# A change to a kernel

A Trainium2 kernel in raw Bass. Each change is traced through the code before it is run; then its result is given, and at the end why.

## The inputs

From the reference program:

~~~python
D_MODEL = 1024
BATCH = 1
SEQ = 512
DEPTH = 2
HEAD_DIM = 64
SB_HEADS = 8
SWA_HEADS = 8
SWA_KV_HEADS = 2
SWA_GROUP = SWA_HEADS // SWA_KV_HEADS
WINDOW = 128
BLOCK = 128
D_FF = 4 * D_MODEL
ROPE_THETA = 10000.0
EPS = 1e-6
NEG = -1e30
SB_W = SB_HEADS * HEAD_DIM
SWA_Q_W = SWA_HEADS * HEAD_DIM
SWA_KV_W = SWA_KV_HEADS * HEAD_DIM
MIX_W = SB_W + SWA_Q_W
IN_W = 3 * SB_W + SWA_Q_W + 2 * SWA_KV_W
kernel_name = "hybrid_stickbreak_swa_sink_block"
_drawn_inputs = setup_inputs
def setup_inputs(seed: int = 0) -> dict:
    key = jax.random.key(seed)
    ks = jax.random.split(key, 12)
    f32 = jnp.float32
    x = jax.random.normal(ks[0], (BATCH, SEQ, D_MODEL), f32)
    positions = jnp.arange(SEQ, dtype=jnp.int32)
    attn_norm = 1.0 + 0.02 * jax.random.normal(ks[1], (DEPTH, D_MODEL), f32)
    w_in = jax.random.normal(ks[2], (DEPTH, D_MODEL, IN_W), f32) * D_MODEL ** -0.5
    sb_norm = 1.0 + 0.02 * jax.random.normal(ks[3], (DEPTH, SB_W), f32)
    swa_norm = 1.0 + 0.02 * jax.random.normal(ks[4], (DEPTH, SWA_Q_W), f32)
    sinks = 0.5 * jax.random.normal(ks[5], (DEPTH, SWA_HEADS), f32)
    w_out = jax.random.normal(ks[6], (DEPTH, MIX_W, D_MODEL), f32) * MIX_W ** -0.5
    mlp_norm = 1.0 + 0.02 * jax.random.normal(ks[7], (DEPTH, D_MODEL), f32)
    w_up = jax.random.normal(ks[8], (DEPTH, D_MODEL, D_FF), f32) * D_MODEL ** -0.5
    w_down = jax.random.normal(ks[9], (DEPTH, D_FF, D_MODEL), f32) * D_FF ** -0.5
    final_norm = 1.0 + 0.02 * jax.random.normal(ks[10], (D_MODEL,), f32)
    return {"x": x, "positions": positions, "attn_norm": attn_norm, "w_in": w_in,
            "sb_norm": sb_norm, "swa_norm": swa_norm, "sinks": sinks, "w_out": w_out,
            "mlp_norm": mlp_norm, "w_up": w_up, "w_down": w_down, "final_norm": final_norm}
def setup_inputs(seed=0):
    import zlib
    import numpy as np
    out = dict(_drawn_inputs(seed))
    spreads = {}
    factors = {'sb_norm': 4.692,
     'swa_norm': 4.351,
     'sinks': 6.128,
     'mlp_norm': 2.934,
     'final_norm': 2.931}
    for name, (base, spread) in spreads.items():
        noise = np.random.default_rng([zlib.crc32(name.encode()), seed]).standard_normal(out[name].shape)
        drawn = base * np.exp(spread * noise) if base else spread * noise
        out[name] = jnp.asarray(drawn.astype(out[name].dtype))
    for name, factor in factors.items():
        out[name] = (out[name] * factor).astype(out[name].dtype)
    return out
~~~

## The kernel

This version passes the check below. Parts that the changes do not touch are left out, as marked.

~~~python
from contextlib import ExitStack
import numpy as np
import concourse.bass as bass
from concourse import mybir
F32 = mybir.dt.float32
F32R = mybir.dt.float32r
I32 = mybir.dt.int32
ALU = mybir.AluOpType
ACT = mybir.ActivationFunctionType
AX = mybir.AxisListType
P = 128
DM = 1024
T = 512
DEPTH = 2
DH = 64
SB_HEADS, SWA_HEADS, KV_HEADS = 8, 8, 2
SB_W, SWA_W = SB_HEADS * DH, SWA_HEADS * DH
PAIRS = SB_HEADS // 2
D_FF = 4 * DM
EPS = 1e-6
NEG = -1e30
THETA = 10000.0
KC = DM // P
NB = T // P
SCALE = DH ** -0.5
IN_TILES = 18
OUT_PACKS = KC // 2
QUARTERS = 4
SWA_OUT, SB_OUT = IN_TILES, IN_TILES + OUT_PACKS
MLP_AT = IN_TILES + 2 * OUT_PACKS
PACKS = MLP_AT + QUARTERS * 2 * KC
SPLIT_SLOTS = 4
RAW_SLOTS = 2
AHEAD = SPLIT_SLOTS - 1
GAINS = KC + KC + KC
SWA_TILE = IN_TILES
SB_TILE = SWA_TILE + KC
MLP_TILE = SB_TILE + KC
DENSE = MLP_TILE + QUARTERS * 2 * KC
PAIR_TILES = lambda p: [("sbq", p), ("sbk", p), ("sbv", p)]
TILES = (PAIR_TILES(0)
          + [("swk", 0), ("swq", 0), ("swq", 1), ("sbq", 1), ("sbk", 1), ("swv", 0), ("sbv", 1), ("sbq", 2), ("sbk", 2), ("swq", 2), ("swq", 3), ("sbv", 2)] + PAIR_TILES(3))
TILE_OF = {kind: t for t, kind in enumerate(TILES)}
COLUMN_BLOCK = {"sbq": 0, "sbk": 4, "sbv": 8, "swq": 12, "swk": 16, "swv": 17}
Z_AT = {0: 0, 1: 512, 3: 896, 2: 1024}
Z_LEN = {j: T - P * j for j in range(NB)}
Z_ALL = sum(Z_LEN.values())
ORDER = """
# ... lines 49 to 65 left out
STEPS = [(word.rstrip("0123456789"), int(word.lstrip("ABCDEFGHKLMNOPQRSTUVWX"))) for word in ORDER.split()]
def numbered(*kinds):
    return {s: n for n, s in enumerate(x for x in STEPS if x[0] in kinds)}
W_USE = numbered("WS", "WT", "NA", "NW", "NS")
W_NORM = {"attention": W_USE["NA", 0], "swa": W_USE["NW", 0], "sb": W_USE["NS", 0], "mlp": len(W_USE)}
W_USES = len(W_USE) + 1
O_USE = numbered("BA", "WA")
O_USES = len(O_USE)
TH_USE, TL_USE, VL_USE = numbered("TH"), numbered("TL"), numbered("VL")
QK_TILES, V_TILES = len(TH_USE), len(VL_USE)
VT_USE, RE_USE = numbered("VT"), numbered("RE")
ROPE_TILES = len(RE_USE)
ROPE_LAST = max(RE_USE, key=RE_USE.get)[1]
SCALED = numbered("TE", "RA")
SWA_STEPS = SWA_HEADS // 4 * NB
SWA_CHUNKS = SWA_HEADS // 2
NORMS = {"attention": 0, "swa": 1, "sb": 2, "mlp": 3}
assert W_NORM["attention"] < W_NORM["swa"] < W_NORM["sb"]
CREDIT = SPLIT_SLOTS
SPLIT_AT = {0: MLP_AT - 1, 6: MLP_AT, 7: MLP_AT + 1}
ADDS = KC - 1
TWO_PI = 2 * np.pi
ROUND = 1.5 * 2.0 ** 23
PI_BELOW = 3.1415925
def pieces(value, bits, n):
    out = []
    for _ in range(n):
        unit = 2.0 ** (np.floor(np.log2(abs(value))) - bits + 1)
        out.append(float(np.round(value / unit) * unit))
        value -= out[-1]
    return out
TWO_PI_PARTS = pieces(TWO_PI, 12, 3)
def slot_of(p):
    return (p if p < MLP_AT else p + 2) % SPLIT_SLOTS
def last_tile(p):
    if p < 0:
        return p
    if p < IN_TILES:
        return p
    if p < MLP_AT:
        return SWA_TILE + 2 * (p - SWA_OUT) + 1
    return MLP_TILE + p - MLP_AT
def free_after(p):
    if p >= MLP_AT + AHEAD:
        return MLP_TILE + p - SPLIT_SLOTS - MLP_AT
    return last_tile(max(q for q in range(p - 1, p - 3 * SPLIT_SLOTS, -1)
                         if slot_of(q if q >= 0 else q + PACKS) == slot_of(p)))
def build(nc, x_in, positions, weights, gains_in, sinks_in, inv_freq_in, out):
    with ExitStack() as ctx:
        def sb(name, shape, dtype=F32):
            return ctx.enter_context(nc.sbuf_tensor(name, shape, dtype))
        def sem(name):
            return ctx.enter_context(nc.semaphore(name))
        Z3 = ctx.enter_context(nc.psum_tensor("Z", [P, 3, T], F32))
        O = ctx.enter_context(nc.psum_tensor("O", [P, T], F32))
        D = ctx.enter_context(nc.psum_tensor("D", [P, 2, T], F32))
        W = ctx.enter_context(nc.psum_tensor("W", [P, 2, T], F32))
        Z = Z3[:, :, :].rearrange("p a b -> p (a b)")
        x = sb("x", [P, KC, T])
        xa = sb("xa", [P, 2, KC, T], F32R)
        xm = sb("xm", [P, 2, KC, T], F32R)
        stage = sb("stage", [P, 2 * PAIRS * T + 4 * Z_ALL], F32R)
        raw = sb("raw", [P, RAW_SLOTS, KC, P])
        w = sb("w", [P, SPLIT_SLOTS, 2, KC, P], F32R)
        work = sb("work", [P, 2, Z_ALL])
        ksw = sb("ksw", [P, 2, T], F32R)
        vsw = sb("vsw", [P, NB, KV_HEADS, 2 * DH], F32R)
        probs = sb("probs", [P, 4, 2 * P])
        pt = sb("pt", [P, 2, 2, T], F32R)
        o = sb("o", [P, 2, T])
        cos = sb("cos", [P, T])
        sin = sb("sin", [P, T])
        kf = sb("kf", [P, 2, T])
        turned = sb("turned", [P, T])
        osw = sb("osw", [P, SWA_CHUNKS, T])
        sin_r = sb("sin_r", [P, T])
        rms_a = sb("rms_a", [P, T])
        rms_w = sb("rms_w", [P, T])
        acc = sb("acc", [P, 2, T])
        other = sb("other", [P, T])
        ident_r = sb("ident_r", [P, P], F32R)
        minus_tri = sb("minus_tri", [P, P], F32R)
        minus_one = sb("minus_one", [P, P], F32R)
        band = sb("band", [P, 2 * P], F32R)
        gains = sb("gains", [P, GAINS * DEPTH + KC])
        sinks = sb("sinks", [P, DEPTH * SWA_HEADS])
        gain = sb("gain", [P, GAINS + KC])
        neg_sink = sb("neg_sink", [P, SWA_HEADS])
        inv_freq = sb("inv_freq", [P, 1])
        small = sb("small", [P, 6, 4])
        flat_m = xm[:, :, :, :].rearrange("p h c t -> p (h c t)")
        qk = flat_m[:, 0:8 * T].rearrange("p (s f t) -> p s f t", s=2, f=4)
        vst = flat_m[:, 8 * T:12 * T].rearrange("p (s j a d) -> p s j a d", s=2, j=NB, a=2)
        qsw = flat_m[:, 12 * T:16 * T].rearrange("p (j f t) -> p j f t", j=2, f=2)
        mix_sb = xa[:, :, 0:PAIRS, :]
        mix_swa = stage[:, 0:2 * PAIRS * T].rearrange("p (h c t) -> p h c t", h=2, c=PAIRS)
        sp_at = 2 * PAIRS * T
        sp = stage[:, sp_at:sp_at + 2 * Z_ALL].rearrange("p (h k) -> p h k", h=2)
        at = stage[:, sp_at + 2 * Z_ALL:].rearrange("p (h k) -> p h k", h=2)
        u = stage[:, 0:2 * KC * T].rearrange("p (h c t) -> p h c t", h=2, c=KC)
        ident = ident_r[:, :].bitcast(F32)
        flat_probs = probs[:, :, :].rearrange("p a b -> p (a b)")
        strict = band[:, 0:P]
        rms2 = flat_probs[:, 0:T]
        sq = [flat_probs[:, T:2 * T], rms_w[:, :]]
        sq_start = [acc[:, 0, :], rms_w[:, :], flat_probs[:, 0:T], flat_probs[:, T:2 * T],
                    acc[:, 1, :], other[:, :], o[:, 1, :], kf[:, 1, :]]
        relu = [o[:, 0, :], o[:, 1, :]]
        w_scores = W[:, :, :].rearrange("p b (i k) -> p (b i) k", i=2)
        d_heads = D[:, :, :].rearrange("p b (m d) -> p b m d", d=DH)
        def v_part(kind, j, f):
            heads = vsw[:, :, :, :] if kind == "swv" else vst[:, j % 2]
            return heads.rearrange("p j a d -> p (j a) d")[:, :, f * DH:(f + 1) * DH]
        def qk_part(kind, j, f):
            return {"swk": ksw[:, f], "swq": qsw[:, j % 2, f], "sbq": qk[:, j % 2, f],
                    "sbk": qk[:, j % 2, 2 + f]}[kind]
        work0, work1 = work[:, 0, 0:T], work[:, 0, T:2 * T]
        cos_r = rms_w[:, :]
        sq_w = turned[:, :].rearrange("p (s i t) -> p s i t", s=2, i=2)
        scratch = {"swa": (flat_probs[:, 0:T], flat_probs[:, T:2 * T])}
        posi = other[:, :].bitcast(I32)
        raw_in = [sem(f"raw_in{i}") for i in range(RAW_SLOTS)]
        x_loaded = [sem(f"x_loaded{i}") for i in range(KC // 2)]
        positions_loaded, sinks_loaded, gains_loaded, out_stored = map(sem, (
            "positions_loaded", "sinks_loaded", "gains_loaded", "out_stored"))
        tile_done, vt_done, w_full, z_full, zx_full, o_full = map(sem, (
            "tile_done", "vt_done", "w_full", "z_full", "zx_full", "o_full"))
        turned_in = sem("turned_in")
        (w_hi, kf_hi, v_hi, sb_ln, sb_hi, z_drained, sb_ahi, swa_exp, pt_hi, o_moved, n_exp, mw_hi, mb_hi, x_hi,
         sq_full, mlp_relu, mlp_hi, trig, kf_moved, swa_sq) = map(sem, (
             "w_hi", "kf_hi", "v_hi", "sb_ln", "sb_hi", "z_drained", "sb_ahi", "swa_exp", "pt_hi", "o_moved",
             "n_exp", "mw_hi", "mb_hi", "x_hi", "sq_full", "mlp_relu", "mlp_hi", "trig", "kf_moved", "swa_sq"))
        (d_drained, scaled, qk_ready, v_ready, w_drained, sb_sp, sb_split, swa_max, swa_rcp, pt_ready,
         o_drained, swa_o, sb_o, mw_norm, mw_ready, mb_ready, x_full, xa_ready, xm_ready, mlp_sq, u_ready, angle,
         start_summed, y_ready, sin_ready) = map(sem, (
             "d_drained", "scaled", "qk_ready", "v_ready", "w_drained", "sb_sp", "sb_split",
             "swa_max", "swa_rcp", "pt_ready", "o_drained", "swa_o", "sb_o", "mw_norm", "mw_ready", "mb_ready",
             "x_full", "xa_ready", "xm_ready", "mlp_sq", "u_ready", "angle",
# ... lines 204 to 216 left out
            def load(at, n):
                sp_.wait_ge(w_ready, at + n + 1)
                sp_.dma_start(raw[:, n % RAW_SLOTS], weights[bass.ds(at + n + RAW_SLOTS, 1)].rearrange(
                    "a p k -> p (a k)")).then_inc(raw_in[n % RAW_SLOTS], 16)
# ... lines 221 to 244 left out
        def _(pe):
            def products(p, bank, rhs, chunks, at0, first, last, ready=None):
                slot = slot_of(p)
                for i, c in enumerate(chunks):
                    if ready is not None:
                        ready(c)
                    k, start, stop = at0 + i, first and i == 0, last and i == len(chunks) - 1
                    pe.matmul(bank, w[:, slot, 0, k], rhs[:, 0, c], start=start, stop=False)
                    pe.matmul(bank, w[:, slot, 0, k], rhs[:, 1, c], start=False, stop=False)
                    mm = pe.matmul(bank, w[:, slot, 1, k], rhs[:, 0, c], start=False, stop=stop)
                return mm
            def take(l, p, tile, q=0):
                pe.wait_ge(w_ready, l * PACKS + q * 2 * KC + p + 1)
                pe.wait_ge(d_drained, l * DENSE + q * 2 * KC + tile + 1)
            def norm(l, which, ready_sem, ready):
                pe.wait_ge(ready_sem, ready)
                pe.wait_ge(w_drained, l * W_USES + W_NORM[which] + 1)
                pe.matmul(W[:, 0, :], minus_one[:, :].bitcast(F32), acc[:, 1 if which == "sb" else 0, :], start=True, stop=True
                          ).then_inc(w_full, 1)
            pe.sem_inc(tile_done, CREDIT)
            with pe.Fori(0, DEPTH) as l:
                for step, n in STEPS:
                    if step == "T":
                        def ready(i):
                            pe.wait_ge(xa_ready, l * KC + i + 1)
                        take(l, n, n)
                        products(n, D[:, n % 2], xa, range(KC // 2), 0, True, False, ready if n == 0 else None)
                    elif step == "U":
                        def ready(i):
                            pe.wait_ge(xa_ready, l * KC + i + 1)
                        products(n, D[:, n % 2], xa, range(KC // 2, KC), KC // 2, False, True,
                                 ready if n == 0 else None).then_inc(tile_done, 1)
                    elif step == "NA":
                        pe.wait_ge(masks, 5)
# ... lines 279 to 288 left out
                    elif step == "WS":
                        pair, b = divmod(n, NB)
                        pe.wait_ge(w_drained, l * W_USES + W_USE[step, n] + 1)
                        if b == 0:
                            pe.wait_ge(qk_ready, l * QK_TILES + 1 + max(
                                TL_USE["TL", TILE_OF["swq", 2 * pair + 1]], TL_USE["TL", TILE_OF["swk", 0]]))
                        k0, at0 = (b - 1, 0) if b else (0, P)
# ... lines 296 to 305 left out
                    elif step == "WT":
                        b = n % NB
                        pe.wait_ge(swa_p, l * SWA_STEPS + n + 1)
                        pe.wait_ge(w_drained, l * W_USES + W_USE[step, n] + 1)
                        for kb in (0, 1) if b else (1,):
                            for i in range(4):
                                mm = pe.transpose(W[:, kb, i * P:(i + 1) * P], probs[:, i, kb * P:(kb + 1) * P], ident)
                        mm.then_inc(w_full, 1)
                    elif step == "WA":
                        b = n % NB
                        pe.wait_ge(pt_ready, l * SWA_STEPS + n + 1)
                        pe.wait_ge(o_drained, l * O_USES + O_USE[step, n] + 1)
                        if n == 0:
                            pe.wait_ge(v_ready, l * V_TILES + VL_USE["VL", TILE_OF["swv", 0]] + 1)
                        kbs = (0, 1) if b else (1,)
                        for g in range(KV_HEADS):
                            heads = slice(g * 2 * P, (g + 1) * 2 * P)
                            for kb in kbs:
                                for f in range(2):
                                    mm = pe.matmul(O[:, heads], vsw[:, b - 1 + kb, g, :], pt[:, f, kb, heads],
                                                   start=kb == kbs[0] and f == 0, stop=kb == 1 and f == 1)
                        mm.then_inc(o_full, 1)
                    elif step == "BS":
                        par, half = n // 2 % 2, slice(n % 2 * DH, n % 2 * DH + DH)
                        pe.wait_ge(z_drained, l * SB_HEADS + n + 1)
                        if n % 2 == 0:
                            pe.wait_ge(qk_ready, l * QK_TILES + 1 + max(
                                TL_USE["TL", TILE_OF["sbk", n // 2]], TL_USE["TL", TILE_OF["sbq", n // 2]]))
                        for j in (0, 1, 3, 2):
                            dst = Z[:, Z_AT[j]:Z_AT[j] + Z_LEN[j]]
                            for f, (kl, ql) in enumerate(((2, 0), (2, 1), (3, 0))):
                                pe.matmul(dst, qk[half, par, kl, j * P:(j + 1) * P], qk[half, par, ql, j * P:T],
                                          start=f == 0 and j != 3, stop=False, skip_group_check=True)
                            mm = pe.matmul(Z[:, Z_AT[j]:Z_AT[j] + P], ident_r[:, :], strict,
                                           start=False, stop=True, skip_group_check=True)
                        mm.then_inc(z_full, 1)
                    elif step == "BX":
                        pe.wait_ge(sb_split, l * SB_HEADS + n + 1)
                        for j in (0, 1, 3, 2):
                            for jj in range(j, NB):
                                at0 = Z_AT[j] + P * (jj - j)
                                for f in range(2):
                                    mm = pe.matmul(Z[:, at0:Z_AT[j] + Z_LEN[j]],
                                                   (minus_tri if jj == j else minus_one)[:, :],
                                                   sp[:, f, Z_AT[jj]:Z_AT[jj] + Z_LEN[jj]],
                                                   start=False, stop=jj == NB - 1 and f == 1, skip_group_check=True)
                        mm.then_inc(zx_full, 1)
                    elif step == "BA":
                        pe.wait_ge(sb_alo, l * SB_HEADS + n + 1)
                        pe.wait_ge(o_drained, l * O_USES + O_USE[step, n] + 1)
                        if n % 2 == 0:
                            pe.wait_ge(v_ready, l * V_TILES + VL_USE["VL", TILE_OF["sbv", n // 2]] + 1)
                        for j in range(NB):
                            for f in range(2):
                                mm = pe.matmul(O[:, j * P:T], vst[:, n // 2 % 2, j, n % 2, :],
                                               at[:, f, Z_AT[j]:Z_AT[j] + Z_LEN[j]],
                                               start=j == 0 and f == 0, stop=j == NB - 1 and f == 1)
                        mm.then_inc(o_full, 1)
                    elif step == "OS":
                        p, tile = SWA_OUT + n // 2, SWA_TILE + n
                        take(l, p, tile)
                        if n == 0:
                            pe.wait_ge(mw_ready, l * SWA_CHUNKS + SWA_CHUNKS)
                        products(p, D[:, tile % 2], mix_swa, range(PAIRS), n % 2 * PAIRS, True, True
                                 ).then_inc(tile_done, 1)
                for d in range(KC):
                    def ready(i):
                        pe.wait_ge(mb_ready, l * PAIRS + i + 1)
                    p, tile = SB_OUT + d // 2, SB_TILE + d
                    take(l, p, tile)
                    products(p, D[:, tile % 2], mix_sb, range(PAIRS), d % 2 * PAIRS, True, True,
                             ready if d == 0 else None).then_inc(tile_done, 1)
                def quarter(q, first):
                    for c in range(KC):
                        def ready(i):
                            pe.wait_ge(xm_ready, l * KC + i + 1)
# ... lines 382 to 388 left out
                        def ready(i):
                            pe.wait_ge(u_ready, l * QUARTERS * KC + q * KC + i + 1)
# ... lines 391 to 401 left out
        def _(act):
            def split(l, p, q=0):
                n = q * 2 * KC + p
                at_layer = p % PACKS
                free = free_after(at_layer) + (DENSE if p >= PACKS else q * 2 * KC)
                act.wait_ge(raw_in[p % 2], l * (PACKS // 2 * 16) + q * (KC * 16) + (p // 2 + 1) * 16)
                act.wait_ge(tile_done, l * DENSE + free + 1 + CREDIT)
                act.activation(w[:, slot_of(at_layer), 0], raw[:, p % 2], ACT.Identity).then_inc(w_hi, 1)
            def norm_exp(use, mean, dst):
                act.wait_ge(w_drained, use + 2)
                act.activation(dst, mean, ACT.Ln)
                act.drain()
                act.activation(dst, dst, ACT.Exp, scale=-0.5).then_inc(n_exp, 1)
            def chunk_hi(dst, count, c, gain):
                act.wait_ge(x_full, count + 1)
                act.activation(dst[:, 0, c], x[:, c], ACT.Identity, scale=gain).then_inc(x_hi, 1)
            def chunk_square(past, c):
                if c == 0:
                    act.activation(acc[:, 0], x[:, c], ACT.Square)
                else:
                    act.wait_ge(sq_added, past + max(c - 2, 0))
                    act.activation(sq[c % 2], x[:, c], ACT.Square).then_inc(sq_full, 1)
# ... lines 424 to 428 left out
            act.wait_ge(raw_in[0], 16)
            act.activation(w[:, 0, 0], raw[:, 0], ACT.Identity).then_inc(w_hi, 1)
            act.wait_ge(gains_loaded, 16)
            for c in range(KC):
                if c % 2 == 0:
                    act.wait_ge(x_loaded[c // 2], 32)
                act.activation(xa[:, 0, c], x[:, c], ACT.Identity, scale=gains[:, c:c + 1]).then_inc(x_hi, 1)
                if c == 5:
                    act.wait_ge(angle, 1)
                act.activation(sq_start[c], x[:, c], ACT.Square).then_inc(sq_full, 1)
            for p in range(1, AHEAD):
                act.wait_ge(raw_in[p % 2], (p // 2 + 1) * 16)
                act.activation(w[:, slot_of(p), 0], raw[:, p % 2], ACT.Identity).then_inc(w_hi, 1)
            act.activation(sin[:, :], sin[:, :], ACT.Sin)
            act.activation(cos[:, :], cos[:, :], ACT.Sin).then_inc(trig, 1)
            act.preload_act_table_set("natural_log_exp_and_others")
            with act.Fori(0, DEPTH) as l:
                for step, n in STEPS:
                    if step == "CH":
                        split(l, n)
                    elif step == "NAE":
                        norm_exp(l * W_USES + W_NORM["attention"], work0, work1)
                    elif step == "NSE":
                        norm_exp(l * W_USES + W_NORM["sb"], work0, work1)
                    elif step == "NWE":
                        norm_exp(l * W_USES + W_NORM["swa"], *scratch["swa"])
                    elif step == "TH":
                        kind, j = TILES[n]
                        act.wait_ge(scaled, l * IN_TILES + SCALED["RA" if kind[:2] == "sw" else "TE", n] + 1)
                        if kind == "swq" and j >= 2:
                            act.wait_ge(w_full, l * W_USES + W_USE["WS", NB - 1] + 1)
                        elif kind != "swk" and j >= 2:
                            act.wait_ge(z_full, l * SB_HEADS + 2 * (j - 2) + 2)
                        act.activation(qk_part(kind, j, 0), D[:, n % 2], ACT.Identity).then_inc(kf_hi, 1)
                    elif step == "RE":
                        act.wait_ge(tile_done, l * DENSE + n + 1 + CREDIT)
                        if RE_USE[step, n]:
                            before = next(x for x in RE_USE if RE_USE[x] == RE_USE[step, n] - 1)[1]
                            act.wait_ge(scaled, l * IN_TILES + SCALED["RA", before] + 1)
                        act.activation(kf[:, n % 2], D[:, n % 2], ACT.Identity,
                                       scale=SCALE if TILES[n][0] == "swq" else 1.0).then_inc(kf_moved, 1)
                    elif step == "VH":
                        kind, j = TILES[n]
                        act.wait_ge(vt_done, l * V_TILES + VT_USE["VT", n] + 1)
                        if kind == "sbv" and j >= 2:
                            act.wait_ge(o_full, l * O_USES + O_USE["BA", 2 * (j - 2) + 1] + 1)
                        act.activation(v_part(kind, j, 0), d_heads[:, n % 2], ACT.Identity).then_inc(v_hi, 1)
                    elif step == "BE":
                        act.wait_ge(z_full, l * SB_HEADS + n + 1)
                        if n > 1:
                            act.wait_ge(sb_alo, l * SB_HEADS + n - 1)
                        act.activation(work[:, n % 2], Z[:, 0:Z_ALL], ACT.Abs)
                        act.drain()
                        act.activation(work[:, n % 2], work[:, n % 2], ACT.Exp, scale=-1.0)
                        act.drain()
                        act.activation(work[:, n % 2], work[:, n % 2], ACT.Ln, bias=1.0).then_inc(sb_ln, 1)
                    elif step == "BH":
                        act.wait_ge(sb_sp, l * SB_HEADS + n + 1)
                        act.activation(sp[:, 0], work[:, n % 2], ACT.Identity).then_inc(sb_hi, 1)
                    elif step == "XE":
                        act.wait_ge(zx_full, l * SB_HEADS + n + 1)
                        act.activation(work[:, n % 2], Z[:, 0:Z_ALL], ACT.Exp).then_inc(z_drained, 1)
                    elif step == "XH":
                        act.drain()
                        if n:
                            act.wait_ge(o_full, l * O_USES + O_USE["BA", n - 1] + 1)
                        act.activation(at[:, 0], work[:, n % 2], ACT.Identity).then_inc(sb_ahi, 1)
                    elif step == "BO":
                        act.wait_ge(o_full, l * O_USES + O_USE["BA", n] + 1)
                        a, b = n % 2 * DH, (1 - n % 2) * DH
                        act.activation(other[a:a + DH, :], O[b:b + DH, :], ACT.Identity).then_inc(o_moved, 1)
                    elif step == "GH":
                        act.wait_ge(sb_o, l * PAIRS + n + 1)
                        if n == 0:
                            act.wait_ge(tile_done, l * DENSE + IN_TILES + CREDIT)
                        act.activation(mix_sb[:, 0, n], o[:, n % 2], ACT.Identity,
                                       scale=gain[:, KC + n:KC + n + 1]).then_inc(mb_hi, 1)
                    elif step == "WE":
                        act.wait_ge(swa_max, l * SWA_STEPS + n + 1)
                        at0 = 0 if n % NB else P
                        for i in range(4):
                            last = act.activation(probs[:, i, at0:], w_scores[:, i, at0:], ACT.Exp,
                                                  bias=small[:, 0, i:i + 1], accum_out=small[:, 3, i:i + 1])
                        last.then_inc(w_drained, 1)
                        act.activation(small[:, 2, :], small[:, 1, :], ACT.Exp).then_inc(swa_exp, 1)
                    elif step == "WH":
                        act.wait_ge(w_full, l * W_USES + W_USE["WT", n] + 1)
                        kb = 0 if n % NB else 1
                        if n:
                            act.wait_ge(o_full, l * O_USES + O_USE["WA", n - 1] + 1)
                        act.activation(pt[:, 0, kb:], W[:, kb:], ACT.Identity).then_inc(pt_hi, 1)
                    elif step == "WO":
                        act.wait_ge(o_full, l * O_USES + O_USE["WA", n] + 1)
                        act.activation(other[0:DH, 0:2 * P], O[DH:P, 0:2 * P], ACT.Identity)
                        act.activation(other[DH:P, 0:2 * P], O[0:DH, 2 * P:T], ACT.Identity).then_inc(o_moved, 1)
                    elif step == "SQ":
                        pair, b = divmod(n, NB)
# ... lines 526 to 531 left out
                    elif step == "MH":
                        act.wait_ge(mw_norm, l * SWA_CHUNKS + n + 1)
                        act.activation(mix_swa[:, 0, n], osw[:, n], ACT.Identity,
                                       scale=gain[:, KC + PAIRS + n:KC + PAIRS + n + 1]).then_inc(mw_hi, 1)
                for d in range(KC):
                    if d in SPLIT_AT:
# ... lines 538 to 540 left out
                split(l, MLP_AT + 2)
                def quarter(q, first, last):
                    for c in range(KC):
                        split(l, MLP_AT + c + AHEAD, q)
                        act.wait_ge(tile_done, l * DENSE + q * 2 * KC + MLP_TILE + c + 1 + CREDIT)
                        act.activation(relu[c % 2], D[:, (MLP_TILE + c) % 2], ACT.Relu).then_inc(mlp_relu, 1)
                        act.wait_ge(mlp_sq, l * QUARTERS * KC + q * KC + c + 1)
                        act.activation(u[:, 0, c], kf[:, c % 2], ACT.Identity).then_inc(mlp_hi, 1)
                        if first and c == 3:
                            norm_exp(l * W_USES + W_NORM["mlp"], work0, work1)
# ... lines 551 to 568 left out
        def _(pool):
            def split(n, p):
                pool.wait_ge(w_hi, n + 1)
                slot = slot_of(p)
                pool.tensor_tensor(w[:, slot, 1], raw[:, p % 2], w[:, slot, 0].bitcast(F32), ALU.subtract
                                   ).then_inc(w_ready, 1)
            def add_squares(past, c):
                if c:
                    pool.wait_ge(sq_full, past + c + 1)
                    pool.tensor_tensor(acc[:, 0], acc[:, 0], sq[c % 2], ALU.add)
                    pool.drain().then_inc(sq_added, 1)
            def constant(dst, value, fill, compare, base, step, channel):
                pool.memset(dst, value)
                pool.drain()
                pool.affine_select(out=dst, in_=dst, compare_op=compare, fill=fill, base=base,
                                   pattern=[[step, dst.shape[1]]], channel_multiplier=channel)
                pool.drain()
            diag, tri, row = (o[:, 0, i * P:(i + 1) * P] for i in range(3))
            constant(diag, 0.0, 1.0, ALU.not_equal, 0, -1, 1)
            constant(tri, -1.0, 0.0, ALU.is_ge, 0, -1, 1)
            pool.memset(row, -1.0)
            window = turned[:, 0:2 * P]
            constant(window, 0.0, NEG, ALU.is_ge, P, -1, 1)
            pool.affine_select(out=window, in_=window, compare_op=ALU.is_gt, fill=NEG, base=0,
                               pattern=[[1, 2 * P]], channel_multiplier=-1)
            pool.drain().then_inc(masks, 1)
            for dst, src in ((ident_r, diag), (minus_tri, tri), (minus_one, row), (band, window)):
                pool.tensor_copy(dst[:, :], src).then_inc(masks, 1)
            split(0, 0)
            for c in range(1, KC // 2):
                pool.wait_ge(sq_full, c + 1)
                pool.tensor_tensor(acc[:, 0], acc[:, 0], sq_start[c], ALU.add)
                pool.drain()
            pool.drain().then_inc(start_added, 1)
            for p in range(1, AHEAD):
                split(p, p)
                if p == 1:
                    pool.wait_ge(start_summed, 1)
                    pool.sem_inc(sq_added, ADDS)
            with pool.Fori(0, DEPTH) as l:
                for step, n in STEPS:
# ... lines 610 to 615 left out
                    elif step == "RM":
                        pool.wait_ge(turned_in, (l * ROPE_TILES + RE_USE["RE", n] + 1) * 64)
                        pool.wait_ge(sin_ready, l + 1)
                        pool.tensor_tensor(turned[:, :], turned[:, :], sin_r[:, :], ALU.mult).then_inc(turned_sin, 1)
                    elif step == "WN":
                        at0 = 0 if n % NB else P
                        pool.wait_ge(swa_rcp, l * SWA_STEPS + n + 1)
                        pool.tensor_tensor(probs[:, :, at0:], probs[:, :, at0:],
                                           small[:, 4, :].unsqueeze(2).to_broadcast([P, 4, 2 * P - at0]),
                                           ALU.mult).then_inc(swa_p, 1)
                    elif step == "SA":
                        total = acc[:, 0, n % NB * P:(n % NB + 1) * P]
# ... lines 628 to 654 left out
        def _(dve):
            def norm_mean(l, use, width, mean):
                dve.wait_ge(w_full, l * W_USES + use + 1)
                dve.tensor_scalar(mean, W[:, 0, :], -1.0 / width, EPS, ALU.mult, ALU.add).then_inc(w_drained, 1)
            def norm_refine(count, mean, guess, dst):
                dve.wait_ge(n_exp, count + 1)
                dve.scalar_tensor_tensor(dst, mean, -0.5, guess, ALU.mult, ALU.mult)
                dve.drain()
                dve.tensor_tensor(dst, dst, guess, ALU.mult)
                dve.drain()
                dve.scalar_tensor_tensor(dst, dst, 1.5, guess, ALU.add, ALU.mult)
                dve.drain()
            def chunk_lo(dst, count, c, gain, ready):
                dve.wait_ge(x_hi, count + 1)
                dve.scalar_tensor_tensor(dst[:, 1, c], x[:, c], gain, dst[:, 0, c].bitcast(F32), ALU.mult,
                                         ALU.subtract).then_inc(ready, 1)
            dve.wait_ge(positions_loaded, 32)
            dve.tensor_copy(kf[:, 0], posi)
# ... lines 673 to 709 left out
            with dve.Fori(0, DEPTH) as l:
# ... lines 711 to 714 left out
                for step, n in STEPS:
# ... lines 716 to 731 left out
                        norm_refine(l * len(NORMS) + NORMS["swa"], *scratch["swa"], rms_w[:, :])
                    elif step == "TE":
                        kind, j = TILES[n]
                        dst = kf[:, n % 2] if kind in ("sbv", "swv") else D[:, n % 2]
                        dve.wait_ge(tile_done, l * DENSE + n + 1 + CREDIT)
                        dve.scalar_tensor_tensor(dst, D[:, n % 2], SCALE if kind == "sbq" else 1.0, rms_a[:, :],
                                                 ALU.mult, ALU.mult).then_inc(scaled, 1)
                    elif step == "RS":
                        dve.wait_ge(kf_moved, l * ROPE_TILES + RE_USE["RE", n] + 1)
                        dve.scalar_tensor_tensor(D[:, n % 2], D[:, n % 2], SCALE if TILES[n][0] == "swq" else 1.0, cos_r,
                                                 ALU.mult, ALU.mult)
                        dve.drain()
                    elif step == "RA":
                        dve.wait_ge(turned_sin, l * ROPE_TILES + RE_USE["RE", n] + 1)
                        dve.tensor_tensor(D[:, n % 2], D[:, n % 2], turned[:, :], ALU.add).then_inc(scaled, 1)
                    elif step == "TL":
                        kind, j = TILES[n]
                        dve.wait_ge(kf_hi, l * QK_TILES + TH_USE["TH", n] + 1)
                        dve.tensor_tensor(qk_part(kind, j, 1), D[:, n % 2], qk_part(kind, j, 0).bitcast(F32),
                                          ALU.subtract).then_inc(qk_ready, 1)
                        dve.drain().then_inc(d_drained, 1)
                    elif step == "VL":
                        kind, j = TILES[n]
                        dve.wait_ge(v_hi, l * V_TILES + VL_USE["VL", n] + 1)
                        dve.tensor_tensor(v_part(kind, j, 1), d_heads[:, n % 2], v_part(kind, j, 0).bitcast(F32),
                                          ALU.subtract).then_inc(v_ready, 1)
                        dve.drain().then_inc(d_drained, 1)
                    elif step == "BP":
                        dve.wait_ge(sb_ln, l * SB_HEADS + n + 1)
                        dve.scalar_tensor_tensor(work[:, n % 2], Z[:, 0:Z_ALL], 0.0, work[:, n % 2], ALU.max,
                                                 ALU.add).then_inc(sb_sp, 1)
                    elif step == "BL":
                        dve.wait_ge(sb_hi, l * SB_HEADS + n + 1)
                        dve.tensor_tensor(sp[:, 1], work[:, n % 2], sp[:, 0].bitcast(F32), ALU.subtract
                                          ).then_inc(sb_split, 1)
                    elif step == "BD":
                        dve.wait_ge(o_moved, l * O_USES + O_USE["BA", n] + 1)
                        a, pair = n % 2 * DH, n // 2
                        last = dve.tensor_tensor(o[a:a + DH, pair % 2], O[a:a + DH, :], other[a:a + DH, :], ALU.add)
                        if n % 2:
                            dve.drain()
                            if pair == 0:
                                dve.tensor_tensor(acc[:, 1], o[:, 0], o[:, 0], ALU.mult)
                            else:
                                dve.tensor_tensor(other[:, :], o[:, pair % 2], o[:, pair % 2], ALU.mult)
# ... lines 777 to 780 left out
                    elif step == "GL":
                        dve.wait_ge(mb_hi, l * PAIRS + n + 1)
                        dve.scalar_tensor_tensor(mix_sb[:, 1, n], o[:, n % 2], gain[:, KC + n:KC + n + 1],
                                                 mix_sb[:, 0, n].bitcast(F32), ALU.mult, ALU.subtract
                                                 ).then_inc(mb_ready, 1)
                        dve.drain()
                    elif step == "WM":
# ... lines 788 to 793 left out
                        dve.drain()
                        dve.tensor_tensor(small[:, 1, :], small[:, 0, :], s, ALU.subtract).then_inc(swa_max, 1)
                    elif step == "WR":
                        dve.wait_ge(swa_exp, l * SWA_STEPS + n + 1)
# ... lines 798 to 806 left out
                    elif step == "WD":
                        pair, b = divmod(n, NB)
                        dve.wait_ge(o_moved, l * O_USES + O_USE["WA", n] + 1)
                        for g in range(KV_HEADS):
                            rows = slice(g * DH, (g + 1) * DH)
                            last = dve.tensor_tensor(
                                osw[rows, 2 * pair:2 * pair + 2, b * P:(b + 1) * P],
                                O[rows, g * 2 * P:(g + 1) * 2 * P].rearrange("p (i t) -> p i t", i=2),
                                other[rows, 0:2 * P].rearrange("p (i t) -> p i t", i=2), ALU.add)
                        last.then_inc(o_drained, 1)
                        dve.drain().then_inc(swa_o, 1)
                    elif step == "MN":
                        dve.tensor_tensor(osw[:, n], osw[:, n], rms_w[:, :], ALU.mult).then_inc(mw_norm, 1)
                    elif step == "ML":
                        dve.wait_ge(mw_hi, l * SWA_CHUNKS + n + 1)
                        dve.scalar_tensor_tensor(mix_swa[:, 1, n], osw[:, n], gain[:, KC + PAIRS + n:KC + PAIRS + n + 1],
                                                 mix_swa[:, 0, n].bitcast(F32), ALU.mult, ALU.subtract
# ... lines 824 to 838 left out
                chunk_lo(xm, l * 2 * KC + 2 * KC - 1, KC - 1, gain[:, 3 * KC - 1:3 * KC], xm_ready)
                def quarter(q, first, last):
                    for c in range(KC):
                        count = l * QUARTERS * KC + q * KC + c
                        dve.wait_ge(mlp_relu, count + 1)
                        dve.tensor_tensor(kf[:, c % 2], relu[c % 2], relu[c % 2], ALU.mult).then_inc(mlp_sq, 1)
                        dve.sem_inc(d_drained, 1)
                        dve.wait_ge(mlp_hi, count + 1)
# ... lines 847 to 854 left out
                    for d in range(KC):
                        tile = MLP_TILE + KC + d
                        dve.wait_ge(tile_done, l * DENSE + q * 2 * KC + tile + 1 + CREDIT)
                        dve.tensor_tensor(other[:, :], D[:, tile % 2], rms2, ALU.mult).then_inc(d_drained, 1)
                        dve.drain()
                        done = dve.tensor_tensor(x[:, d], x[:, d], other[:, :], ALU.add)
# ... lines 861 to 872 left out
            for c in range(KC):
                dve.scalar_tensor_tensor(x[:, c], x[:, c], gains[:, DEPTH * GAINS + c:DEPTH * GAINS + c + 1],
                                         rms_a[:, :], ALU.mult, ALU.mult).then_inc(y_ready, 1)
def kernel(**inputs):
    import concourse.bacc as bacc
# ... lines 878 to 884 left out
    def pack(part):
        return part.reshape(KC, P, P).transpose(1, 0, 2)
# ... lines 887 to 889 left out
        for kind, j in TILES:
# ... lines 891 to 906 left out
    half = DH // 2
    inv_freq = np.tile((1.0 / (THETA ** (np.arange(half) * (2.0 / DH)))).astype(np.float32), P // half)[:, None]
# ... lines 909 to 915 left out
    args = [nc.dram_tensor(k, v.shape, mybir.dt.from_np(v.dtype), kind="ExternalInput").ap() for k, v in arrays.items()]
    args.append(nc.dram_tensor("out_x", (DM, T), F32, kind="ExternalOutput").ap())
# ... lines 918 to 921 left out
~~~

## The check

Each version is built for the chip and then run in the instruction-level simulator with its race detector on. The run must end, and the outputs must be finite and agree with the reference within bounds. A version can fail by a data race, a semaphore race, a deadlock, NaN or inf, wrong values, a read of memory that it has not written, or a refusal by the build. The simulator fills memory that was never written with NaN and refuses most reads of bytes that still belong to an earlier tile.

## Change 1, to the kernel above

~~~diff
--- before.py
+++ after.py
@@ -124,11 +124,14 @@
         x = sb("x", [P, KC, T])
         xa = sb("xa", [P, 2, KC, T], F32R)
         xm = sb("xm", [P, 2, KC, T], F32R)
+        stage_at = nc.sbuf_base
         stage = sb("stage", [P, 2 * PAIRS * T + 4 * Z_ALL], F32R)
+        osw = nc.alloc_sbuf_tensor_at("osw", [P, SWA_CHUNKS, T], F32, offset=stage_at + 4 * PAIRS * T)
         raw = sb("raw", [P, RAW_SLOTS, KC, P])
         w = sb("w", [P, SPLIT_SLOTS, 2, KC, P], F32R)
         work = sb("work", [P, 2, Z_ALL])
         ksw = sb("ksw", [P, 2, T], F32R)
+        qsw = sb("qsw", [P, 2, 2, T], F32R)
         vsw = sb("vsw", [P, NB, KV_HEADS, 2 * DH], F32R)
         probs = sb("probs", [P, 4, 2 * P])
         pt = sb("pt", [P, 2, 2, T], F32R)
@@ -137,7 +140,7 @@
         sin = sb("sin", [P, T])
         kf = sb("kf", [P, 2, T])
         turned = sb("turned", [P, T])
-        osw = sb("osw", [P, SWA_CHUNKS, T])
+        head_rows = sb("head_rows", [P, 2])
         sin_r = sb("sin_r", [P, T])
         rms_a = sb("rms_a", [P, T])
         rms_w = sb("rms_w", [P, T])
@@ -154,9 +157,9 @@
         inv_freq = sb("inv_freq", [P, 1])
         small = sb("small", [P, 6, 4])
         flat_m = xm[:, :, :, :].rearrange("p h c t -> p (h c t)")
-        qk = flat_m[:, 0:8 * T].rearrange("p (s f t) -> p s f t", s=2, f=4)
-        vst = flat_m[:, 8 * T:12 * T].rearrange("p (s j a d) -> p s j a d", s=2, j=NB, a=2)
-        qsw = flat_m[:, 12 * T:16 * T].rearrange("p (j f t) -> p j f t", j=2, f=2)
+        qsb = flat_m[:, 0:4 * T].rearrange("p (s f t) -> p s f t", s=2, f=2)
+        ksb = flat_m[:, 4 * T:12 * T].rearrange("p (s a f t) -> p s a f t", s=2, a=2, f=2)
+        vst = flat_m[:, 12 * T:16 * T].rearrange("p (s j a d) -> p s j a d", s=2, j=NB, a=2)
         mix_sb = xa[:, :, 0:PAIRS, :]
         mix_swa = stage[:, 0:2 * PAIRS * T].rearrange("p (h c t) -> p h c t", h=2, c=PAIRS)
         sp_at = 2 * PAIRS * T
@@ -177,8 +180,7 @@
             heads = vsw[:, :, :, :] if kind == "swv" else vst[:, j % 2]
             return heads.rearrange("p j a d -> p (j a) d")[:, :, f * DH:(f + 1) * DH]
         def qk_part(kind, j, f):
-            return {"swk": ksw[:, f], "swq": qsw[:, j % 2, f], "sbq": qk[:, j % 2, f],
-                    "sbk": qk[:, j % 2, 2 + f]}[kind]
+            return {"swk": ksw[:, f], "swq": qsw[:, j % 2, f], "sbq": qsb[:, j % 2, f]}[kind]
         work0, work1 = work[:, 0, 0:T], work[:, 0, T:2 * T]
         cos_r = rms_w[:, :]
         sq_w = turned[:, :].rearrange("p (s i t) -> p s i t", s=2, i=2)
@@ -326,15 +328,15 @@
                                                    start=kb == kbs[0] and f == 0, stop=kb == 1 and f == 1)
                         mm.then_inc(o_full, 1)
                     elif step == "BS":
-                        par, half = n // 2 % 2, slice(n % 2 * DH, n % 2 * DH + DH)
+                        q, k = qsb[:, n // 2 % 2], ksb[:, n // 2 % 2, n % 2]
                         pe.wait_ge(z_drained, l * SB_HEADS + n + 1)
                         if n % 2 == 0:
                             pe.wait_ge(qk_ready, l * QK_TILES + 1 + max(
                                 TL_USE["TL", TILE_OF["sbk", n // 2]], TL_USE["TL", TILE_OF["sbq", n // 2]]))
                         for j in (0, 1, 3, 2):
                             dst = Z[:, Z_AT[j]:Z_AT[j] + Z_LEN[j]]
-                            for f, (kl, ql) in enumerate(((2, 0), (2, 1), (3, 0))):
-                                pe.matmul(dst, qk[half, par, kl, j * P:(j + 1) * P], qk[half, par, ql, j * P:T],
+                            for f, (kl, ql) in enumerate(((0, 0), (0, 1), (1, 0))):
+                                pe.matmul(dst, k[:, kl, j * P:(j + 1) * P], q[:, ql, j * P:T],
                                           start=f == 0 and j != 3, stop=False, skip_group_check=True)
                             mm = pe.matmul(Z[:, Z_AT[j]:Z_AT[j] + P], ident_r[:, :], strict,
                                            start=False, stop=True, skip_group_check=True)
@@ -459,7 +461,13 @@
                             act.wait_ge(w_full, l * W_USES + W_USE["WS", NB - 1] + 1)
                         elif kind != "swk" and j >= 2:
                             act.wait_ge(z_full, l * SB_HEADS + 2 * (j - 2) + 2)
-                        act.activation(qk_part(kind, j, 0), D[:, n % 2], ACT.Identity).then_inc(kf_hi, 1)
+                        if kind == "sbk":
+                            for a in range(2):
+                                last = act.activation(ksb[:, j % 2, a, 0], D[:, n % 2], ACT.Identity,
+                                                      scale=head_rows[:, a:a + 1])
+                        else:
+                            last = act.activation(qk_part(kind, j, 0), D[:, n % 2], ACT.Identity)
+                        last.then_inc(kf_hi, 1)
                     elif step == "RE":
                         act.wait_ge(tile_done, l * DENSE + n + 1 + CREDIT)
                         if RE_USE[step, n]:
@@ -587,6 +595,10 @@
             constant(diag, 0.0, 1.0, ALU.not_equal, 0, -1, 1)
             constant(tri, -1.0, 0.0, ALU.is_ge, 0, -1, 1)
             pool.memset(row, -1.0)
+            for a in range(2):
+                pool.memset(head_rows[:, a:a + 1], 0.0)
+                pool.drain()
+                pool.memset(head_rows[a * DH:(a + 1) * DH, a:a + 1], 1.0)
             window = turned[:, 0:2 * P]
             constant(window, 0.0, NEG, ALU.is_ge, P, -1, 1)
             pool.affine_select(out=window, in_=window, compare_op=ALU.is_gt, fill=NEG, base=0,
@@ -747,8 +759,15 @@
                     elif step == "TL":
                         kind, j = TILES[n]
                         dve.wait_ge(kf_hi, l * QK_TILES + TH_USE["TH", n] + 1)
-                        dve.tensor_tensor(qk_part(kind, j, 1), D[:, n % 2], qk_part(kind, j, 0).bitcast(F32),
-                                          ALU.subtract).then_inc(qk_ready, 1)
+                        if kind == "sbk":
+                            for a in range(2):
+                                last = dve.scalar_tensor_tensor(
+                                    ksb[:, j % 2, a, 1], D[:, n % 2], head_rows[:, a:a + 1],
+                                    ksb[:, j % 2, a, 0].bitcast(F32), ALU.mult, ALU.subtract)
+                        else:
+                            last = dve.tensor_tensor(qk_part(kind, j, 1), D[:, n % 2], qk_part(kind, j, 0).bitcast(F32),
+                                                     ALU.subtract)
+                        last.then_inc(qk_ready, 1)
                         dve.drain().then_inc(d_drained, 1)
                     elif step == "VL":
                         kind, j = TILES[n]
~~~

### Trace

1. The hunks, in order.
- `stage_at` taken before `stage`; `osw` (F32, [128, 4, 512]) placed at `stage_at + 4 * PAIRS * T`.
- `qsw` gets its own tensor, F32R [128, 2, 2, 512].
- The old `osw` tensor goes; `head_rows` [128, 2] is new.
- `xm` is re-cut into `qsb`, `ksb`, `vst`.
- `qk_part` loses "sbk".
- PE BS: operands span 128 partitions.
- ACT TH, "sbk": two activations scaled by `head_rows`; `kf_hi` on the last.
- Pool: memsets and drains of `head_rows`.
- DVE TL, "sbk": two `scalar_tensor_tensor`; `qk_ready` on the last.

2. Space. `osw` leaves (4·512·4 = 8192 B), `qsw` arrives (2·2·512·4 = 8192 B), `head_rows` adds 8 B. The growth is too small to need a sum.

3. Where does `osw` land? The offset is 4·4·512 = 8192 B into `stage`, and `osw` is 8192 B long: bytes 8192..16384, elements 2048..4096. `mix_swa` is elements 0..4096 as (h=2, c=4, t=512), so h=1 is 2048..4096. Hence `osw[:, n]` is exactly the bytes of `mix_swa[:, 1, n]`. `sp` starts at `sp_at` = 4096, just past it. `u` is elements 0..8192, with `u[:, 0, c]` at c·512, so `u[:, 0, 4..7]` cover `osw` as well.

4. Does anything overwrite `osw[:, n]` before its last read? WD writes it, SQ and MN read it, MN rewrites it and increments `mw_norm`. MH waits `mw_norm >= l*4 + n + 1` and writes `mix_swa[:, 0, n]`, elements below 2048, outside `osw`. ML waits `mw_hi >= l*4 + n + 1` (1 for the first chunk, 4 for n=3, 8 for the last), so MH's read is complete. ML reads `osw[:, n]` and writes `mix_swa[:, 1, n]`: same start byte, same element order, each element read before its result is written. It touches no other chunk, so the order holds.

5. Are bytes read under a name that did not write them? ML reads `osw[:, n]`, last written by MN as `osw`. PE OS reads `mix_swa[:, 1, c]` through `rhs[:, 1, c]` after `mw_ready >= l*4 + 4`, all four written by ML as `stage`. In the MLP, ACT writes `u[:, 0, c]` as `stage` before `u_ready`. In layer 1, WD covers `osw[rows, 2*pair:2*pair+2, b*P:(b+1)*P]` for g in 0..1, pair 0..1, b 0..3, which is all 128 rows, 4 chunks and 512 columns. SQ with the same n reads after it; its body is left out. Each printed read follows a write under its own name.

6. Does the F32 alias upset the float32r operand? The matmul reads those bytes as `stage`, whose last writer is ML with an F32R output. The Trainium skill does not say how the build treats a second tensor over the same bytes.

7. Does WD of layer 1 overwrite `u` while PE reads it? WD waits `o_moved` for its WA use; WO increments that after `o_full`, attached to the last WA matmul. The Trainium skill, "TensorE: Matmul & The Clock Gate", states that matmuls start and finish in program order, so layer 0's down matmuls are complete. In the other direction, ACT's `u[:, 0, 4]` write follows the quarter's `tile_done` wait; those tiles come after OS on PE, which waited for all four ML. Both directions are ordered.

8. The re-cut of `xm`. `qsb` takes 0..2048, `ksb` 2048..6144 (2·2·2·512 = 4096), `vst` 6144..8192 (2·4·2·128 = 2048). They are disjoint and fill 16·512. Layer 1's first TH writes over the MLP's `xm`: TH waits `scaled`, TE waits `tile_done >= DENSE + n + 1 + CREDIT`, raised by a PE tile later than every up matmul. The MLP's rewrite of `xm` is behind `x_full`, whose increments lie in left-out lines; all of `xm` held attention operands before too. `qsw` in its own tensor now has one conflict fewer, and TH/TL write both halves before WS's `qk_ready` wait.

9. Slot reuse in `ksb`. For j=2, TH waits `z_full >= l*8 + 2`, so BS 0 and BS 1, the readers of `ksb[:, 0, 0]` and `ksb[:, 0, 1]`, are done. For j=3 it waits l·8+4, covering BS 2 and 3. BS 1 now reads all of `qsb[:, 0]`, and "sbq" j=2 takes the same branch. TL follows TH through `kf_hi`. Slot 0 and slot 1 are both safe.

10. One increment for two instructions. TH's two activations write `ksb[.., 0, 0]` and `ksb[.., 1, 0]`, disjoint, and neither reads the other. The Trainium skill, "PSUM — Partial Sum Buffer", calls the ScalarE and VectorE queues strict FIFO and requires the increment on the producing instruction; both `last.then_inc` lines sit there. The same pattern in WE and WD depends on that property. TL waits `kf_hi` before touching bank `D[:, n % 2]`, so ACT and DVE do not meet in it. Counts per tile remain one `kf_hi`, one `qk_ready` and one `d_drained`, so no wait value shifts.

11. Operands. The `head_rows[:, a:a+1]` scale is an F32 [128, 1] SBUF pointer. TL takes one PSUM tensor; the pointer and `ksb` both start at partition 0. Pool memsets start at partitions 0 and 64 in SBUF. BS has a [128, 128] stationary and a moving operand 512, 384, 128, 256 wide, into unchanged banks with unchanged flags. All are legal.

12. Values. For a=0, `head_rows[:, 0]` is 1 on rows 0..63 and 0 on 64..127. High part is D·mask rounded; low part is D·mask minus high, 0 on masked rows. The 128-row contraction for head n%2 adds 0·q for the other head, whose q rows are written by full-partition TH and TL and are finite. Pairs (0,0), (0,1), (1,0) match the old (2,0), (2,1), (3,0). The scores are unchanged.

13. Is `head_rows` ready and ordered? Pool writes column 0 zero, drain, column 0 rows 0..63 one, then column 1 zero, drain, rows 64..127 one. The undrained neighbours touch different columns. The `constant(window, ...)` drain and `pool.drain().then_inc(masks, 1)` follow. PE's NA waits `masks >= 5`. The first "sbk" TH waits `scaled`, from TE, which multiplies by `rms_a`; that comes from `norm_refine` after `n_exp`, `w_drained` and `w_full` of the NA use. The NA body and the DVE call are left out, but the printed helpers give the chain Pool, PE, DVE, ACT. TL adds `kf_hi` on top.

14. Weighing. No printed line yields a fault that is certain or even schedule-dependent. The riskiest new access is WD's layer-1 write of `osw` over `u`, closed by `dve.wait_ge(o_moved, ...)` behind `o_full` on PE. Next is the in-place ML, closed by `mw_hi`. The remaining doubt is the handling of the aliased name by the build or simulator. The version is expected to pass.

Verdict before the run: it passes the check (chance of passing: 70 in 100).

### Result

The version failed with a data race.

~~~text
RaceCondition: Serialization hazard (Pool instruction with Q7 core 0 writing SBUF partitions 64-79 then Pool instruction with Q7 core 4 writing SBUF partitions 64-79): the earlier instruction is Pool instruction #14 and engine Pool is only synchronized with Pool instructions through #13 when the current instruction issues; two Q7 cores both reading, or both writing, the same 16 SBUF partitions at the same time can corrupt data and hang the Pool engine (seen on trn2 hardware). Make the Pool engine wait for the earlier instruction's completion before it issues the current one.
Earlier instruction:
I-4461 :  PL Memset out=[dt.float32@head_rows_set+129:[[2, 64], [1, 1]]] mode=Const constant=1065353216 
Current instruction:
I-4462 :  PL Memset out=[dt.float32@turned_set:[[512, 128], [1, 256]]] mode=Const constant=0 
~~~

## Trying a fix

The message names two Pool writes. #14 is the memset of 1.0 (bits 1065353216) at `head_rows_set+129`: 129 = 64*2 + 1, so `a` is 1, over 64 partitions from 64. The current one zeroes `window`, 128 partitions by 256 columns of `turned`. Q7 cores count from an operand's start partition, so core 0 serves 64-79 in the former and core 4 in the latter. The bytes differ; the shared partitions are the hazard. The loop drains only between its two memsets, leaving #14 unfinished when `constant(window, ...)` issues. The added `pool.memset(head_rows[a * DH:(a + 1) * DH, a:a + 1], 1.0)` set it off. A repair must complete #14 before the next Pool instruction. A drain ending the loop body does so; for `a` = 0 both neighbours start at partition 0 and agree.

~~~diff
--- before.py
+++ after.py
@@ -600,4 +600,5 @@
                 pool.drain()
                 pool.memset(head_rows[a * DH:(a + 1) * DH, a:a + 1], 1.0)
+                pool.drain()
             window = turned[:, 0:2 * P]
             constant(window, 0.0, NEG, ALU.is_ge, P, -1, 1)
~~~

The new drain completes the memset from partition 64 before `window` is zeroed, and the inner drain already separates it from the full-height memset in front. No increment is added, so `masks` still counts 5, and no space is used. The remaining risk is a fault hidden behind this early stop: `osw` sharing bytes with `mix_swa` and `u`, or the doubled instructions in TH and TL. Their printed waits order them, so a pass is more likely. Chance of passing: 83 in 100.

The patched version passed the check.

The run confirms that draining after I-4461 removes the reported hazard and that the check finds no second fault behind it; the patched version was not run on a chip. "Their printed waits order them" claims more than the print shows: the order of `osw` against its other uses and against `u` also rests on left-out lines, among them the body of SQ and the down matmuls of the MLP. The patch cures the fault and keeps the whole change. Its drain for `a` = 0 is not needed by this rule; one drain after the loop would do. "A repair must complete #14" is too strong: a full-height `affine_select` building the column would need no such wait.

## Why change 1 failed

The Trainium skill, "GPSIMD Engine Reference", states that consecutive Pool instructions are no barrier between Q7 cores. The message adds that two cores may not both read, or both write, the same 16 partitions at once, here even at different bytes, and reports possible corruption and hangs on trn2. Before the change, `pool.memset(row, -1.0)` stood in front of the `window` memset; both start at partition 0, so each core kept its partitions.

The trace in hindsight. Step 13 reached the failing pair without naming it. Its sentence "The undrained neighbours touch different columns" fits only the neighbours within `head_rows`, and it treats byte overlap as the only hazard between Pool instructions. For what comes next it looked ahead to the drain inside `constant`, which follows that helper's `pool.memset(dst, value)`. Step 11 noted "Pool memsets start at partitions 0 and 64" but checked legality alone, not which Q7 core serves the one at 64. Step 14's "No printed line yields a fault that is certain or even schedule-dependent" is therefore false. The `osw` alias, which it ranked as riskiest, is unchanged in the patched version, so the build and the simulator accept it.

To carry over. When a change brings together Pool compute instructions whose operands start at different partitions, check whether two Q7 cores can both read, or both write, the same 16 partitions. If they can, a drain or a completion wait must separate the two instructions, even where the tensors differ.
